# A change to a kernel

A Trainium2 kernel in raw Bass. Each change is traced through the code before it is run; then its result is given, and at the end why.

## The inputs

From the reference program:

~~~python
D_MODEL = 2048
BATCH = 1
SEQ = 256
DEPTH = 1
GRID_W = 64
N_MIXERS = 3
NORM_EPS = 1e-6
NEG_INF = -1e30
DA_HEADS = 8
DA_HEAD_DIM = 128
DA_WIDTH = DA_HEADS * 2 * DA_HEAD_DIM
DA_Q_BLOCK = 128
GLA_HEADS = 4
GLA_KEY_DIM = D_MODEL // 2
GLA_VAL_DIM = D_MODEL
GLA_DK = GLA_KEY_DIM // GLA_HEADS
GLA_DV = GLA_VAL_DIM // GLA_HEADS
GLA_GATE_RANK = 16
GLA_TAU = 16.0
GLA_CHUNK = 64
NA_HEADS = 64
NA_HEAD_DIM = 32
NA_WIDTH = NA_HEADS * NA_HEAD_DIM
NA_ROWS = 8
NA_COLS = 16
MOE_GROUPS = 4
MOE_EXPERTS_PER_GROUP = 8
MOE_EXPERTS = MOE_GROUPS * MOE_EXPERTS_PER_GROUP
MOE_TOP_K = 2
MOE_D_FF = 512
MOE_BLOCK = 128
kernel_name = "hybrid_diffattn_gla_natten_hmoe_encoder"
~~~

The reference program's inputs, by name, type and shape:

~~~text
x: float32 [1, 256, 2048]
c: float32 [1, 2048]
ada_w: float32 [1, 2048, 12288]
ada_b: float32 [1, 12288]
norm1_g: float32 [1, 2048]
norm2_g: float32 [1, 2048]
router_g_w: float32 [1, 2048, 4]
router_g_b: float32 [1, 4]
router_e_w: float32 [1, 2048, 32]
router_e_b: float32 [1, 32]
moe_w_gu: float32 [1, 32, 2048, 1024]
moe_w_d: float32 [1, 32, 512, 2048]
da_w_in: float32 [1, 2048, 6144]
da_w_out: float32 [1, 2048, 2048]
da_lam_q1: float32 [1, 128]
da_lam_k1: float32 [1, 128]
da_lam_q2: float32 [1, 128]
da_lam_k2: float32 [1, 128]
da_subln_g: float32 [1, 256]
gla_w_in: float32 [0, 2048, 6176]
gla_gate_w2_f: float32 [0, 16, 1024]
gla_gate_b_f: float32 [0, 1024]
gla_gate_w2_b: float32 [0, 16, 1024]
gla_gate_b_b: float32 [0, 1024]
gla_norm_g: float32 [0, 512]
gla_w_out: float32 [0, 2048, 2048]
na_w_in: float32 [0, 2048, 6144]
na_rpb: float32 [0, 64, 15, 31]
na_w_out: float32 [0, 2048, 2048]
final_g: float32 [2048]
~~~

## The kernel

This version passes the check below. Parts that the changes do not touch are left out, as marked.

~~~python
import math
from contextlib import ExitStack
import concourse.bass as bass
from concourse import mybir
P = 128
T = 256
TT = T // P
D = 2048
KT = D // P
HEADS, HD = 8, 128
VD = 2 * HD
EXPERTS, GROUPS, PER_GROUP = 32, 4, 8
# ... lines 13 to 23 left out
OUT_CH = 8
QKV_CH = 3 * HEADS
MOE_CH0 = QKV_CH + OUT_CH
ADA_BLK = 512
ADA_CH = 4
BIG = 1e30
class Chain:
    def __init__(self, engine, sem):
        self.engine, self.sem, self.base, self.n = engine, sem, 0, 0
# ... lines 33 to 37 left out
        self.before, self.per_turn = self.base + self.n, per_turn
        self.base, self.n = turn * per_turn + self.before, 0
    def end_loop(self, turns):
        assert self.n == self.per_turn, (self.n, self.per_turn)
        self.base, self.n = self.before + turns * self.per_turn, 0
def encoder_layer(nc, x, c, ada_w, ada_b, norm1_g, norm2_g, router_g_w, router_g_b, router_e_w, router_e_b,
# ... lines 44 to 46 left out
    ALU, ACT, AX = mybir.AluOpType, mybir.ActivationFunctionType, mybir.AxisListType
    X = AX.X
    ctx = ExitStack()
    with ctx:
        def sb(name, shape, dt=f32):
            return ctx.enter_context(nc.sbuf_tensor(name, shape, dt))
        def sem(name):
            return ctx.enter_context(nc.semaphore(name))
        ring = sb("ring", [P, RING, CH])
        ada_ring = sb("ada_ring", [P, ADA_CH, 2048])
        region_a = sb("region_a", [P, 4096])
        region_b = sb("region_b", [P, 4096])
        arena = sb("arena", [P, 6656])
        ident = sb("ident", [P, P])
        ones = sb("ones", [P, P])
        before = sb("before", [P, P])
# ... lines 63 to 71 left out
        stat = sb("stat", [P, 48])
        x_tok = region_a[:].rearrange("p (a d) -> p a d", a=TT)
        attn_t = region_a[:].rearrange("p (k t) -> p k t", k=KT)
        y_acc = x_tok
        h_t = region_b[:].rearrange("p (k t) -> p k t", k=KT)
        x_res = region_b[:].rearrange("p (a d) -> p a d", a=TT)
        x1_t = ada_ring[:, 0, 0:1024].rearrange("p (a k t) -> p a k t", a=2, k=2)
# ... lines 79 to 84 stand in the diff
        def carve(start, *shape):
            n = math.prod(shape)
            v = arena[:, start:start + n]
            if len(shape) == 2:
# ... lines 89 to 102 left out
        gate2 = carve(2048, D)
        sel = carve(4096, TT, QUAD, SLOTS)
        sel_w = carve(4352, TT, QUAD, SLOTS)
        sel_t = carve(4608, TT, P)
        hid_s = [carve(4864 + 128 * i, P) for i in range(4)]
        hid_t = carve(5376, FT, SLOTS)
# ... lines 109 to 114 stand in the diff
        chosen = rt[:, 136:200].rearrange("p (a n) -> p a n", a=TT)
        e_log, e_log2, e_hot1, e_hot2 = (rt[:, 200 + 16 * i:216 + 16 * i].rearrange("p (a n) -> p a n", a=TT)
                                         for i in range(4))
        g_hot, rt_exp_in = (rt[:, 264 + 8 * i:272 + 8 * i].rearrange("p (a n) -> p a n", a=TT) for i in range(2))
# ... lines 119 to 123 left out
        psum = ctx.enter_context(nc.psum_tensor("psum", [P, 8, 512], f32))
        B_Q, B_K, B_V, B_S, B_AT, B_O, B_MOD = 0, 1, 2, 3, 5, 6, 7
        EARLY_BANK = (B_Q, B_K, B_V, B_AT, B_O)
        B_LOGIT = 2
        B_G, B_GU, B_HT, B_D = 0, 4, 5, 6
        C_G, N1_G, N2_G, F_G, SUB_G, LAM = 0, 16, 32, 48, 64, 66
        SH1, SC1, G1, SH2, SC2, G2 = (KT * i for i in range(6))
        ssq, rstd = stat[:, 0:2], stat[:, 2:4]
        neg_max = stat[:, 4:8].rearrange("p (a b) -> p a b", a=2)
        den = stat[:, 8:12].rearrange("p (a b) -> p a b", a=2)
        rden = stat[:, 12:16].rearrange("p (a b) -> p a b", a=2)
        neg_lam = stat[:, 16:17]
        lam_tmp = stat[:, 17:21]
        osq, omid = stat[:, 21:23], stat[:, 23:25]
        ssq8 = stat[:, 26:42].rearrange("p (a b) -> p a b", a=2)
        w_loaded = [sem(f"w_loaded{i}") for i in range(RING)]
        w_used = sem("w_used")
        ada_loaded = [sem(f"ada_loaded{i}") for i in range(ADA_CH)]
        ada_used = sem("ada_used")
# ... lines 143 to 149 stand in the diff
        lam_prod, lam_summed, lam_exp = sem("lam_prod"), sem("lam_summed"), sem("lam_exp")
        x_squared, x_mean, x_root, x_scaled = map(sem, ("x_squared", "x_mean", "x_root", "x_scaled"))
        x_transposed, x_copied = sem("x_transposed"), sem("x_copied")
        mod_summed, mod_ready = sem("mod_summed"), sem("mod_ready")
        h_ready = sem("h_ready")
        qkv_ready = sem("qkv_ready")
        s_done, s_read, max_ready, e_done, a_ready = map(sem, ("s_done", "s_read", "max_ready", "e_done", "a_ready"))
        at_done, at_copied, o_done, o_squared, o_mean, o_root, o_rstd, o_normed, ot_done, ot_copied = map(
            sem, ("at_done", "at_copied", "o_done", "o_squared", "o_mean", "o_root", "o_rstd", "o_normed",
                  "ot_done", "ot_copied"))
# ... lines 160 to 176 stand in the diff
        def w_gu(e):
            return moe_w_gu[0, bass.ds(e, 1), :, :].rearrange("e (k p) n -> p (e k) n", p=P)
        def w_d(e):
# ... lines 180 to 182 left out
        def moe_slot(j):
            return (MOE_CH0 + j) % RING
        def moe_loads(m, j):
            return m + (MOE_CH0 + j) // RING + 1
        block = ctx.enter_context(nc.Block())
        @block.sync
        def _(sp):
# ... lines 190 to 202 left out
            def load_head(h, par):
                for j in range(3):
                    if not isinstance(h, int):
                        sp.wait_ge(w_used, h * 3 + (j - RING + 1))
                    sp.dma_start(slot16(3 * par + j), w_in[:, :, bass.ds(h * VD + D * j, VD)])\
                        .then_inc(w_loaded[3 * par + j], 16)
            sp.wait_ge(ada_used, 2 * ADA_CH)
# ... lines 210 to 239 left out
            for a in range(TT):
                sp.wait_ge(out_ready, a + 1)
                sp.dma_start(out[0, P * a:P * (a + 1), :], x_res[:, a, :]).then_inc(stored, 16)
            sp.wait_ge(stored, 16 * TT)
        @block.gpsimd
        def _(gp):
            step = Chain(gp, consts_step)
            nc.gpsimd.memset(ones[:], 1.0).then_inc(consts_ready, 1)
# ... lines 248 to 255 left out
            nc.gpsimd.iota(neg_dist, pattern=[[P, TT], [-1, T]], base=0, channel_multiplier=1,
                           allow_small_or_imprecise_dtypes=True).then_inc(dist_ready, 1)
            def load_ada(b, cols):
                for j in range(ADA_CH):
                    if not (isinstance(b, int) and b == 0):
                        gp.wait_ge(ada_used, b * ADA_CH + (j - ADA_CH + 1))
                    gp.dma_start(ada_ring[:, j, :].rearrange("p (k n) -> p k n", k=4),
                                 w_ada[:, 4 * j:4 * j + 4, bass.ds(cols, ADA_BLK)]).then_inc(ada_loaded[j], 16)
            load_ada(0, 0)
            load_ada(1, D)
            with gp.Fori(1, 4) as m:
                load_ada(m * 2, m * ADA_BLK)
                load_ada(m * 2 + 1, m * ADA_BLK + D)
            with gp.Fori(8, 24) as b:
                load_ada(b, b * ADA_BLK)
            gp.wait_ge(ada_used, 24 * ADA_CH)
            gp.wait_ge(mod_ready, 12)
            nc.gpsimd.tensor_tensor(diag, ident[:].unsqueeze(1).to_broadcast([P, KT, P]),
                                    mod[:, G1:G1 + KT].unsqueeze(2).to_broadcast([P, KT, P]), ALU.mult)\
                .then_inc(diag_ready, 1)
            gp.wait_ge(w_used, QKV_CH)
            gp.dma_start(x_res, x[0].rearrange("(a p) d -> p a d", p=P)).then_inc(x_again, 16)
            gp.wait_ge(gate_spread, 4)
            gp.wait_ge(mod_ready, 24)
# ... lines 280 to 287 stand in the diff
                .then_inc(diag_ready, 1)
        @block.tensor
        def _(pe):
            mm = nc.tensor.matmul
            pe.wait_ge(vecs_loaded, 160)
            pe.wait_ge(consts_ready, 4)
            nc.tensor.transpose(psum[:, B_MOD, 0:70], raw_vecs[0:70, :], ident[0:70, 0:70])\
                .then_inc(vecs_transposed, 1)
            nc.tensor.transpose(psum[:, B_MOD, 128:224], raw_adab[0:96, :], ident[0:96, 0:96])\
                .then_inc(vecs_transposed, 1)
            pe.wait_ge(lam_prod, 1)
            mm(psum[:, B_O, 0:2], ones[:], lam_tmp[:, 0:2], start=True, stop=True).then_inc(lam_summed, 1)
            def sum_mod(b, par):
                pe.wait_ge(ada_used, b * ADA_CH + ADA_CH)
                if isinstance(b, int) and b == 0:
                    pe.wait_ge(cols_ready, 2)
                else:
                    pe.wait_ge(mod_ready, b)
                for j in range(4):
                    last = mm(psum[:, B_MOD, 4 * par + j:4 * par + j + 1], acc[:, par, P * j:P * (j + 1)],
                              ones[:, 0:1], start=True, stop=True)
                last.then_inc(mod_summed, 1)
            sum_mod(0, 0)
            for r in range(8):
# ... lines 312 to 315 left out
                for k in (2 * r, 2 * r + 1):
                    for a in range(TT):
                        at = (k % 2) * T + a * P
                        last = nc.tensor.transpose(psum[:, r % 4, at:at + P], x_tok[:, a, P * k:P * (k + 1)], ident[:])
                last.then_inc(x_transposed, 1)
            sum_mod(1, 1)
            def scores(h, par):
                pe.wait_ge(qkv_ready, h * 3 + 2)
                for a in range(TT):
                    if not (isinstance(h, int) and h == 0):
                        pe.wait_ge(s_read, h * 2 + (a - 1))
                    for i in range(2):
                        last = mm(psum[:, B_S + a, T * i:T * (i + 1)], q_t[:, par, i, P * a:P * (a + 1)],
                                  k_t[:, par, i, :], start=True, stop=True)
                    last.then_inc(s_done, 1)
            def transpose_probs(h):
# ... lines 332 to 335 left out
                for a in range(TT):
                    pe.wait_ge(a_ready, h * 2 + (a + 1))
                    for kk in range(TT):
                        at = (TT * a + kk) * P
                        last = nc.tensor.transpose(psum[:, B_AT, at:at + P], prob[:, a, 0, P * kk:P * (kk + 1)],
                                                   ident[:])
                last.then_inc(at_done, 1)
            def attend(h, par):
# ... lines 344 to 348 left out
                for a in range(TT):
                    for kk in range(TT):
                        last = mm(psum[:, B_O, VD * a:VD * (a + 1)], prob_t[:, a, kk, :], v_tok[:, par, kk, :],
                                  start=kk == 0, stop=kk == TT - 1)
                last.then_inc(o_done, 1)
            def transpose_out(h):
                for a in range(TT):
                    pe.wait_ge(o_normed, h * 2 + (a + 1))
                    for half in range(2):
                        at = half * T + a * P
                        last = nc.tensor.transpose(psum[:, B_AT, at:at + P], o_norm[:, a, P * half:P * (half + 1)],
                                                   ident[:])
                last.then_inc(ot_done, 1)
            def qk_product(h, par, j):
                s = 3 * par + j
                pe.wait_ge(w_loaded[s], w_turn(h, par))
                pe.wait_ge(qkv_ready, h * 3 + (j - 2))
                for i in range(2):
                    for k in range(KT):
                        last = mm(psum[:, B_Q + j, T * i:T * (i + 1)], slot16(s)[:, k, P * i:P * (i + 1)],
                                  h_t[:, k, :], start=k == 0, stop=k == KT - 1)
                last.then_inc(w_used, 1)
            def v_product(h, par):
                s = 3 * par + 2
                pe.wait_ge(w_loaded[s], w_turn(h, par))
                pe.wait_ge(qkv_ready, h * 3)
                for a in range(TT):
                    for k in range(KT):
                        last = mm(psum[:, B_V, VD * a:VD * (a + 1)], h_t[:, k, P * a:P * (a + 1)],
                                  slot16(s)[:, k, :], start=k == 0, stop=k == KT - 1)
# ... lines 379 to 393 stand in the diff
                    pe.wait_ge(w_loaded[n], 16)
                for a in range(2):
                    for k in range(4 * m, 4 * m + 4):
                        w, h = slot16(n), h_t[:, k, :]
                        lhs, rhs = (h[:, P * a:P * (a + 1)], w[:, k, :]) if n == 2 else (w[:, k, P * a:P * (a + 1)], h)
                        last = mm(psum[:, EARLY_BANK[n], T * a:T * (a + 1)], lhs, rhs, start=k == 0 and a == 0,
                                  stop=k == KT - 1, skip_group_check=True)
                if m == 3:
                    last.then_inc(w_used, 1)
            for m in range(3):
                pe.wait_ge(h_ready, m + 1)
                for n in range(5):
                    quarter(n, m)
                    if n == 1:
                        sum_mod(2 * m + 2, 0)
                sum_mod(2 * m + 3, 1)
            pe.wait_ge(h_ready, 4)
            for n in range(4):
                quarter(n, 3)
            scores(0, 0)
# ... lines 414 to 438 stand in the diff
                pe.wait_ge(x1_ready, ch + 1)
                if ch >= 2:
                    pe.wait_ge(x1_copied, ch - 1)
                for k in range(2):
                    for a in range(TT):
                        at = k * T + a * P
                        cols = VD * ch + P * k
                        last = nc.tensor.transpose(psum[:, ch % 2, at:at + P], x_res[:, a, cols:cols + P], ident[:])
                last.then_inc(x1_transposed, 1)
            def add_logits(ch):
                pe.wait_ge(x1_copied, ch + 1)
                if ch == 0:
                    pe.wait_ge(router_scaled, 1)
                for a in range(TT):
                    for k in range(2):
                        last = mm(psum[:, B_LOGIT, 36 * a:36 * (a + 1)], x1_t[:, ch % 2, k, P * a:P * (a + 1)],
                                  router_wa[:, 2 * ch + k, :], start=ch == 0 and a == 0 and k == 0,
                                  stop=ch == OUT_CH - 1 and k == 1, skip_group_check=True)
                last.then_inc(logits_added, 1)
            for ch in range(OUT_CH):
# ... lines 459 to 462 left out
                for a in range(TT):
                    for k in range(KT):
                        last = mm(psum[:, 3 + ch % 4, VD * a:VD * (a + 1)], attn_t[:, k, P * a:P * (a + 1)],
                                  slot16(n % RING)[:, k, :], start=k == 0, stop=k == KT - 1)
                last.then_inc(w_used, 1)
                if ch == 0:
# ... lines 469 to 476 stand in the diff
                    for k in range(KT):
                        last = mm(psum[:, B_MOD, 0:36], mod[:, SH2 + k:SH2 + k + 1].to_broadcast([P, P]),
                                  router_w[:, k, :], start=k == 0, stop=k == KT - 1)
                    last.then_inc(bias_spread, 1)
# ... lines 481 to 487 left out
            pe.wait_ge(assigned, 1)
            mm(psum[:, B_HT, 0:32], before[:], chosen[:, 0, :], start=True, stop=True)
            mm(psum[:, B_HT, 32:64], before[:], chosen[:, 1, :], start=True, stop=False)
# ... lines 491 to 496 stand in the diff
                    pe.wait_ge(ht_copied, g * QUAD)
                for a in range(TT):
# ... lines 499 to 518 stand in the diff
                        if j == 0 and not (first and i == 0):
                            pe.wait_ge(hid_ready, m)
                        for kk in range(4):
                            k = 4 * j + kk
                            for n in range(4):
                                last = mm(psum[32 * n:32 * n + 32, B_GU, 0:256].rearrange("p (a b) -> p a b", a=2),
                                          x_items[:, k, SLOTS * i:SLOTS * (i + 1)], w[:, kk, :, n, :],
                                          start=k == 0, stop=k == KT - 1)
                        if j < 3:
                            last.then_inc(w_used, 1)
                    last.then_inc(w_used, 1)
                    pe.wait_ge(hid_ready, m + 1)
                    if i == 0:
                        pe.wait_ge(selt_copied, g + 1)
                    nc.tensor.transpose(psum[:, B_HT, 0:P], hid_s[3], ident[:]).then_inc(ht_done, 1)
                    pe.wait_ge(ht_copied, m + 1)
                    if not (first and i < 2):
                        pe.wait_ge(o_act, m * 2 - 2)
                        pe.wait_ge(o_dve, m * 2 - 2)
                    for j in (4, 5):
# ... lines 539 to 541 left out
                        for kk in range(2):
                            k = 2 * (j - 4) + kk
                            for n in range(4):
                                last = mm(psum[32 * n:32 * n + 32, B_D + i % 2, :], hid_t[:, k, :], w[:, kk, n, :],
                                          start=k == 0, stop=k == FT - 1)
                        last.then_inc(w_used, 1)
                pe.wait_ge(o_act, g * 2 * QUAD + 2 * QUAD)
                pe.wait_ge(o_dve, g * 2 * QUAD + 2 * QUAD)
# ... lines 550 to 556 stand in the diff
            with pe.Fori(1, MAIN) as g:
                moe_group(g)
            pe.wait_ge(tables_ready, 1)
            extra_groups = pe.value_load(extra_i[0:1, EXTRA:EXTRA + 1], min_val=0, max_val=EXTRA // QUAD)
            with pe.Fori(0, EXTRA // QUAD) as g:
# ... lines 562 to 572 stand in the diff
            act.wait_ge(cols_ready, 1)
            A(silu_c[:], vcols[:, C_G:C_G + KT], ACT.Exp, scale=-1.0).then_inc(silu_exp, 1)
            act.wait_ge(lam_summed, 1)
            A(lam_tmp[:, 2:4], psum[:, B_O, 0:2], ACT.Exp).then_inc(lam_exp, 1)
            act.wait_ge(x_loaded, 16)
            for a in range(TT):
                A(region_b[:, D * a:D * (a + 1)], x_tok[:, a, :], ACT.Square,
                  accum_out=ssq[:, a:a + 1]).then_inc(x_squared, 1)
            act.wait_ge(x_mean, 1)
            A(rstd, rstd, ACT.Sqrt).then_inc(x_root, 1)
            for r in range(8):
                act.wait_ge(x_transposed, r + 1)
                A(region_b[:, 512 * r:512 * (r + 1)], psum[:, r % 4, :], ACT.Copy).then_inc(x_copied, 1)
            def exps(h):
                for a in range(TT):
                    act.wait_ge(max_ready, h * 2 + (a + 1))
                    for i in range(2):
                        A(prob[:, a, i, :], prob[:, a, i, :], ACT.Exp, bias=neg_max[:, a, i:i + 1],
                          accum_out=den[:, a, i:i + 1]).then_inc(e_done, 1)
            def copy_qkv(h, par, j):
                dst = (q_t, k_t, v_tok)[j][:, par, :, :].rearrange("p a b -> p (a b)")
                act.wait_ge(w_used, h * 3 + (j + 1))
                early = isinstance(h, int) and h == 1 and j < 2
                A(dst, psum[:, EARLY_BANK[3 + j] if early else B_Q + j, :], ACT.Copy, scale=HD ** -0.5 if j == 0 else 1.0).then_inc(qkv_ready, 1)
            def copy_probs(h):
                act.wait_ge(at_done, h + 1)
                A(prob_t.rearrange("p a b c -> p (a b c)"), psum[:, B_AT, :], ACT.Copy).then_inc(at_copied, 1)
            def norm_out(h):
                act.wait_ge(o_done, h + 1)
                for a in range(TT):
                    A(o_norm[:, a, :], psum[:, B_O, VD * a:VD * (a + 1)], ACT.Square,
                      accum_out=osq[:, a:a + 1]).then_inc(o_squared, 1)
                act.wait_ge(o_mean, h + 1)
                A(omid, omid, ACT.Sqrt).then_inc(o_root, 1)
                act.wait_ge(o_rstd, h + 1)
                for a in range(TT):
                    A(o_norm[:, a, :], psum[:, B_O, VD * a:VD * (a + 1)], ACT.Copy,
                      scale=omid[:, a:a + 1]).then_inc(o_normed, 1)
            def copy_out(h):
                act.wait_ge(ot_done, h + 1)
                for half in range(2):
                    A(attn_t[:, bass.ds(h * 2 + half, 1), :].rearrange("p a b -> p (a b)"),
                      psum[:, B_AT, T * half:T * (half + 1)], ACT.Copy,
                      scale=vcols[:, SUB_G + half:SUB_G + half + 1]).then_inc(ot_copied, 1)
            def head(h, par):
                exps(h - 1)
                copy_qkv(h, par, 0)
                copy_probs(h - 1)
                copy_qkv(h, par, 1)
                norm_out(h - 1)
                copy_qkv(h, par, 2)
                copy_out(h - 1)
# ... lines 625 to 632 left out
            norm_out(0)
            copy_out(0)
            with act.Fori(1, HEADS // 2) as pair:
# ... lines 636 to 647 stand in the diff
                    if ch + a:
                        act.wait_ge(x1_squared, TT * ch + a)
                    A(junk, x_res[:, a, VD * ch:VD * (ch + 1)], ACT.Square,
                      accum_out=ssq8[:, a, ch:ch + 1]).then_inc(x1_squared, 1)
                if ch == 0:
                    for n, b in enumerate((0, 1, B_LOGIT, B_MOD)):
                        act.wait_ge(gate_spread, 5 + n)
                        A(gate2[:, 512 * n:512 * (n + 1)], psum[:, b, :], ACT.Copy).then_inc(gate_ready, 1)
                act.wait_ge(x1_transposed, ch + 1)
                if ch >= 2:
                    act.wait_ge(logits_added, ch - 1)
                A(x1_t[:, ch % 2, :, :].rearrange("p k t -> p (k t)"), psum[:, ch % 2, :], ACT.Copy)\
                    .then_inc(x1_copied, 1)
            act.wait_ge(x1_mean, 1)
            A(rstd, rstd, ACT.Sqrt).then_inc(x1_root, 1)
            act.wait_ge(shifted, 1)
# ... lines 664 to 669 stand in the diff
                for i in range(QUAD):
                    m = g * QUAD + i
                    act.wait_ge(w_used, m * RING + (MOE_CH0 + 4))
                    A(hid_s[0], psum[:, B_GU, 0:P], ACT.Exp, scale=-1.0).then_inc(gate_exp, 1)
                    act.wait_ge(ht_done, m + 1)
                    A(hid_t.rearrange("p a b -> p (a b)"), psum[:, B_HT, 0:P], ACT.Copy).then_inc(ht_copied, 1)
                    act.wait_ge(w_used, m * RING + (MOE_CH0 + 6))
                    for n in (0, 1):
                        A(o_items[32 * i:32 * i + 32, 512 * n:512 * (n + 1)],
                          psum[32 * n:32 * n + 32, B_D + i % 2, :], ACT.Copy).then_inc(o_act, 1)
            with act.Fori(0, MAIN) as g:
                moe_group(g)
            act.wait_ge(tables_ready, 1)
            extra_groups = act.value_load(extra_i[0:1, EXTRA:EXTRA + 1], min_val=0, max_val=EXTRA // QUAD)
            with act.Fori(0, EXTRA // QUAD) as g:
# ... lines 685 to 698 stand in the diff
            v.tensor_copy(adab[:], psum[:, B_MOD, 128:224]).then_inc(cols_ready, 1)
            dve.wait_ge(cols_ready, 1)
            v.tensor_tensor(lam_tmp[:, 0:2], vcols[:, LAM:LAM + 2], vcols[:, LAM + 2:LAM + 4], ALU.mult)\
# ... lines 702 to 708 left out
            dve.wait_ge(dist_ready, 1)
# ... lines 710 to 714 left out
            def ada_chunk(b, par, j):
                dve.wait_ge(ada_loaded[j], b * 16 + 16)
                if j == 0 and not (isinstance(b, int) and b < 2):
                    dve.wait_ge(mod_summed, b - 1)
                for kk in range(4):
                    k = 4 * j + kk
                    w = ada_ring[:, j, ADA_BLK * kk:ADA_BLK * (kk + 1)]
                    if k == 0:
                        ins = v.tensor_scalar(acc[:, par, :], w, silu_c[:, k:k + 1], None, ALU.mult)
                    else:
                        ins = v.scalar_tensor_tensor(out=acc[:, par, :], in0=w, scalar=silu_c[:, k:k + 1],
                                                     in1=acc[:, par, :], op0=ALU.mult, op1=ALU.add)
                    if kk < 3:
                        step.link(ins)
                ins.then_inc(ada_used, 1)
                dve.wait_ge(ada_used, b * ADA_CH + (j + 1))
            def keep_mod(b, par, col):
                dve.wait_ge(mod_summed, b + 1)
                v.tensor_tensor(mod[:, bass.ds(col, 4)], psum[:, B_MOD, 4 * par:4 * par + 4],
                                adab[:, bass.ds(col, 4)], ALU.add).then_inc(mod_ready, 1)
            def early_col(b):
                return (b % 2) * SC1 + (b // 2) * 4
            def make_h(m):
                dve.wait_ge(mod_ready, 2 * m + 2)
# ... lines 739 to 741 left out
                for k in range(4 * m, 4 * m + 4):
                    last = v.tensor_scalar(h_t[:, k, :], h_t[:, k, :], a1[:, k:k + 1], mod[:, SH1 + k:SH1 + k + 1],
# ... lines 744 to 748 left out
            v.tensor_scalar(rstd, ssq, 1.0 / D, EPS, ALU.mult, ALU.add).then_inc(x_mean, 1)
            dve.wait_ge(x_root, 1)
            step.link(v.reciprocal(rstd, rstd))
            for a in range(TT):
                v.tensor_scalar(x_tok[:, a, :], x_tok[:, a, :], rstd[:, a:a + 1], None, ALU.mult).then_inc(x_scaled, 1)
            for b in range(1, 8):
                for j in range(ADA_CH):
                    ada_chunk(b, b % 2, j)
                    if j == 0:
                        keep_mod(b - 1, (b - 1) % 2, early_col(b - 1))
# ... lines 759 to 762 left out
            keep_mod(7, 1, early_col(7))
            make_h(3)
            def add_bias(h):
                step.link(v.tensor_scalar(neg_dist, neg_dist, 0.5, None, ALU.mult))
                for a in range(TT):
                    dve.wait_ge(s_done, h * 2 + (a + 1))
                    if a == 0 and not (isinstance(h, int) and h == 0):
                        dve.wait_ge(at_done, h)
                    v.tensor_tensor(prob[:, a, :, :], psum[:, B_S + a, :].rearrange("p (i k) -> p i k", i=2),
                                    neg_dist[:, a:a + 1, :].to_broadcast([P, 2, T]), ALU.add).then_inc(s_read, 1)
                    dve.wait_ge(s_read, h * 2 + (a + 1))
                    v.reduce_max(neg_max[:, a, :], prob[:, a, :, :], X, negate=True).then_inc(max_ready, 1)
            def combine(h):
                for a in range(TT):
                    dve.wait_ge(e_done, h * 4 + (2 * a + 2))
                    step.link(v.reciprocal(rden[:, a, :], den[:, a, :]))
                    step.link(v.tensor_tensor(rden[:, a, 1:2], rden[:, a, 1:2], neg_lam, ALU.mult))
                    step.link(v.tensor_scalar(prob[:, a, 0, :], prob[:, a, 0, :], rden[:, a, 0:1], None, ALU.mult))
                    v.scalar_tensor_tensor(out=prob[:, a, 0, :], in0=prob[:, a, 1, :], scalar=rden[:, a, 1:2],
                                           in1=prob[:, a, 0, :], op0=ALU.mult, op1=ALU.add).then_inc(a_ready, 1)
            def out_rstd(h):
                dve.wait_ge(o_squared, h * 2 + 2)
# ... lines 785 to 802 stand in the diff
            ada_chunk(9, 1, 0)
            ada_chunk(9, 1, 1)
            add_bias(0)
            ada_chunk(9, 1, 2)
# ... lines 807 to 828 stand in the diff
            out_rstd(HEADS - 1)
            dve.wait_ge(router_loaded, 64)
            v.tensor_tensor(router_wa, router_w[:], a2[:].unsqueeze(2).to_broadcast([P, KT, 36]), ALU.mult)\
                .then_inc(router_scaled, 1)
            dve.wait_ge(gate_ready, 4)
            dve.wait_ge(x_again, 16)
            for ch in range(OUT_CH):
                cols = slice(VD * ch, VD * (ch + 1))
                dve.wait_ge(w_used, QKV_CH + ch + 1)
                if ch:
                    dve.wait_ge(x1_ready, ch)
                v.tensor_tensor(y_tmp, psum[:, 3 + ch % 4, :].rearrange("p (a n) -> p a n", a=TT),
                                gate1[:, cols].unsqueeze(1).to_broadcast([P, TT, VD]), ALU.mult).then_inc(y_read, 1)
                dve.wait_ge(y_read, ch + 1)
                v.tensor_tensor(x_res[:, :, cols], x_res[:, :, cols], y_tmp, ALU.add).then_inc(x1_ready, 1)
                if ch == 2:
                    dve.wait_ge(bias_spread, 1)
                    step.link(v.tensor_tensor(router_b[:], router_b[:], psum[:, B_MOD, 0:36], ALU.add))
            dve.wait_ge(x1_squared, OUT_CH * TT)
            step.link(v.reduce_sum(ssq, ssq8, X))
            v.tensor_scalar(rstd, ssq, 1.0 / D, EPS, ALU.mult, ALU.add).then_inc(x1_mean, 1)
            dve.wait_ge(x1_root, 1)
            step.link(v.reciprocal(rstd, rstd))
            dve.wait_ge(logits_added, OUT_CH)
# ... lines 853 to 904 left out
            n_over, counts, first, upto = rt_n
# ... lines 906 to 944 left out
            def moe_group(g, first_group=False):
# ... lines 946 to 955 left out
                for a in range(TT):
                    ins = v.tensor_scalar(sel[:, a, :, :], sel[:, a, :, :], rstd[:, a:a + 1], None, ALU.mult)
# ... lines 958 to 960 left out
                for q in range(4):
                    ks = slice(4 * q, 4 * q + 4)
                    dve.wait_ge(gathered, g * 4 + (q + 1))
                    step.link(v.tensor_tensor(x_items[:, ks, :],
                                              psum[:, B_G + q, :].rearrange("p (k s) -> p k s", k=4),
                                              a2[:, ks].unsqueeze(2).to_broadcast([P, 4, P]), ALU.mult))
                    v.tensor_tensor(x_items[:, ks, :], x_items[:, ks, :],
                                    mod[:, SH2 + 4 * q:SH2 + 4 * q + 4].unsqueeze(2).to_broadcast([P, 4, P]), ALU.add)\
                        .then_inc(items_ready, 1)
                for i in range(QUAD):
                    m = g * QUAD + i
                    dve.wait_ge(gate_exp, m + 1)
                    step.link(v.tensor_scalar_add(hid_s[1], hid_s[0], 1.0))
                    step.link(v.reciprocal(hid_s[2], hid_s[1]))
                    step.link(v.tensor_tensor(hid_s[1], hid_s[2], psum[:, B_GU, 0:P], ALU.mult))
                    v.tensor_tensor(hid_s[3], hid_s[1], psum[:, B_GU, P:2 * P], ALU.mult).then_inc(hid_ready, 1)
                    dve.wait_ge(w_used, m * RING + (MOE_CH0 + 6))
                    for n in (2, 3):
                        v.tensor_copy(o_items[32 * i:32 * i + 32, 512 * n:512 * (n + 1)],
                                      psum[32 * n:32 * n + 32, B_D + i % 2, :]).then_inc(o_dve, 1)
# ... lines 981 to 992 stand in the diff
            moe_group(0, first_group=True)
            per_group = 2 * TT + 1 + 4 + 3 * QUAD
            with dve.Fori(1, MAIN) as g:
                step.start_loop(g - 1, per_group)
                moe_group(g)
            step.end_loop(MAIN - 1)
            extra_groups = dve.value_load(extra_i[0:1, EXTRA:EXTRA + 1], min_val=0, max_val=EXTRA // QUAD)
            with dve.Fori(0, EXTRA // QUAD) as g:
                with dve.If(g < extra_groups):
                    step.start_loop(g, per_group)
# ... lines 1003 to 1024 stand in the diff
def kernel(**inputs):
    import numpy as _np
    import concourse.bacc as _bacc
    from concourse import mybir as _mybir
# ... lines 1029 to 1039 left out
~~~

## The check

Each version is built for the chip and then run in the instruction-level simulator with its race detector on. The run must end, and the outputs must be finite and agree with the reference within bounds. A version can fail by a data race, a semaphore race, a deadlock, NaN or inf, wrong values, a read of memory that it has not written, or a refusal by the build. The simulator fills memory that was never written with NaN and refuses most reads of bytes that still belong to an earlier tile. The race detector takes semaphore waits and drains, with what follows from them, as order. Queue order serves between TensorE's matmuls and transposes, except in the row-tile case below; on another engine it does not order a compute instruction's write after an earlier compute instruction's read, whatever the distance. It also counts as data races, when nothing orders them, two engines on one PSUM bank and 32-partition quadrant, reads included; two matmuls from different row tiles of one tiling mode into one bank and quadrant; and two Pool instructions in which different Q7 cores both read or both write the same 16 partitions, the cores being counted from each operand's start partition. A wait on an engine's compute instruction covers its earlier compute instructions. Most reads of SBUF or PSUM bytes last written under another tensor's name are refused, padding included.

## Change 1, to the kernel above

~~~diff
--- before.py
+++ after.py
@@ -79,6 +79,7 @@
         router_wa = ada_ring[:, 0, 1024:1600].rearrange("p (k n) -> p k n", k=KT)
         over = [ada_ring[:, 1, 512 * i:512 * (i + 1)].rearrange("p (a b) -> p a b", a=EXTRA) for i in range(3)]
         junk = ada_ring[:, 1, 1536:1792]
+        final_gain = ada_ring[:, 0, :]
         x_items = ada_ring[:, 2, :].rearrange("p (k s) -> p k s", k=KT)
         diag = ada_ring[:, 3, :].rearrange("p (k s) -> p k s", k=KT)
         gate1 = ada_ring[:, 2, :]
@@ -109,6 +110,7 @@
         y_tmp = carve(5504, TT, T)
         rank1 = carve(6016, TT, ITEMS)
         weight = carve(6112, TT, ITEMS)
+        y_part = [ada_ring[:, 1, 512 * i:512 * (i + 1)] for i in range(2)]
         rt = carve(6208, 448)
         logits = rt[:, 0:72].rearrange("p (a n) -> p a n", a=TT)
         by_group = rt[:, 72:136].rearrange("p (a n) -> p a n", a=TT * GROUPS)
@@ -143,7 +145,7 @@
         vecs_loaded, x_loaded, router_loaded, x_again = map(sem, ("vecs_loaded", "x_loaded", "router_loaded",
                                                                   "x_again"))
         consts_step, consts_ready = sem("consts_step"), sem("consts_ready")
-        dist_ready = sem("dist_ready")
+        dist_ready, spare_ready = sem("dist_ready"), sem("spare_ready")
         dve_step, act_step = sem("dve_step"), sem("act_step")
         vecs_transposed, cols_ready = sem("vecs_transposed"), sem("cols_ready")
         silu_exp, silu_ready = sem("silu_exp"), sem("silu_ready")
@@ -160,17 +162,17 @@
         diag_ready, gate_spread, gate_ready = sem("diag_ready"), sem("gate_spread"), sem("gate_ready")
         y_read, x1_ready, x1_squared = sem("y_read"), sem("x1_ready"), sem("x1_squared")
         x1_mean, x1_root = sem("x1_mean"), sem("x1_root")
-        x1_transposed, x1_copied, logits_added, router_scaled, bias_spread, y_zeroed = map(
-            sem, ("x1_transposed", "x1_copied", "logits_added", "router_scaled", "bias_spread", "y_zeroed"))
+        x1_transposed, x1_copied, logits_added, router_scaled, bias_spread, y_started = map(
+            sem, ("x1_transposed", "x1_copied", "logits_added", "router_scaled", "bias_spread", "y_started"))
         shifted, route_exp, assigned, ranked, tables_ready = map(
             sem, ("shifted", "route_exp", "assigned", "ranked", "tables_ready"))
         sel_ready, selt_done, selt_copied, gathered, items_ready = map(
             sem, ("sel_ready", "selt_done", "selt_copied", "gathered", "items_ready"))
-        gu_done, gate_exp, hid_ready, ht_done, ht_copied, d_done, o_dve, o_act, y_done, y_added = map(
-            sem, ("gu_done", "gate_exp", "hid_ready", "ht_done", "ht_copied", "d_done", "o_dve", "o_act",
-                  "y_done", "y_added"))
-        x2_ready, x2_squared, x2_mean, x2_root, fin_spread, out_ready, stored, fin_step = map(
-            sem, ("x2_ready", "x2_squared", "x2_mean", "x2_root", "fin_spread", "out_ready", "stored", "fin_step"))
+        gu_done, gate_exp, hid_ready, ht_done, ht_copied, o_dve, o_act, y_done, y_taken, y_added = map(
+            sem, ("gu_done", "gate_exp", "hid_ready", "ht_done", "ht_copied", "o_dve", "o_act",
+                  "y_done", "y_taken", "y_added"))
+        x2_ready, x2_squared, x2_mean, x2_root, out_ready, stored, fin_step = map(
+            sem, ("x2_ready", "x2_squared", "x2_mean", "x2_root", "out_ready", "stored", "fin_step"))
         w_in = da_w_in[0].rearrange("(k p) n -> p k n", p=P)
         w_out = da_w_out[0].rearrange("(k p) n -> p k n", p=P)
         w_ada = ada_w[0].rearrange("(k p) n -> p k n", p=P)
@@ -280,8 +282,6 @@
             nc.gpsimd.tensor_tensor(diag, ident[:].unsqueeze(1).to_broadcast([P, KT, P]),
                                     mod[:, G2:G2 + KT].unsqueeze(2).to_broadcast([P, KT, P]), ALU.mult)\
                 .then_inc(diag_ready, 1)
-            gp.wait_ge(w_used, MOE_CH0)
-            nc.gpsimd.memset(region_a[:], 0.0).then_inc(y_zeroed, 1)
             gp.wait_ge(gate_spread, 8)
             nc.gpsimd.tensor_tensor(diag, ident[:].unsqueeze(1).to_broadcast([P, KT, P]),
                                     vcols[:, F_G:F_G + KT].unsqueeze(2).to_broadcast([P, KT, P]), ALU.mult)\
@@ -379,15 +379,17 @@
                 last.then_inc(w_used, 1)
             def w_turn(h, par):
                 return 16 if isinstance(h, int) else (h - par) * 8 + 16
-            def head(h, par):
+            def head(h, par, b, third=False):
                 scores(h - 1, 1 - par)
                 qk_product(h, par, 0)
-                sum_mod(h * 2 + 7, 1)
+                sum_mod(*b(0))
                 transpose_probs(h - 1)
                 qk_product(h, par, 1)
-                sum_mod(h * 2 + 8, 0)
+                sum_mod(*b(1))
                 attend(h - 1, 1 - par)
                 v_product(h, par)
+                if third:
+                    sum_mod(*b(2))
                 transpose_out(h - 1)
             def quarter(n, m):
                 if m == 0:
@@ -414,25 +416,28 @@
             quarter(4, 3)
             sum_mod(8, 0)
             v_product(1, 1)
-            sum_mod(9, 1)
             transpose_probs(0)
             attend(0, 0)
             transpose_out(0)
-            sum_mod(10, 0)
-            with pe.Fori(1, HEADS // 2) as pair:
-                head(pair * 2, 0)
-                head(pair * 2 + 1, 1)
+            with pe.Fori(1, 3) as pair:
+                head(pair * 2, 0, lambda i: (pair * 4 + (5 + i), (1 + i) % 2))
+                head(pair * 2 + 1, 1, lambda i: (pair * 4 + (7 + i), (1 + i) % 2))
+            head(6, 0, lambda i: (17 + i, (17 + i) % 2), third=True)
+            head(7, 1, lambda i: (20 + i, (20 + i) % 2), third=True)
             last_head = HEADS - 1
             scores(last_head, 1)
             sum_mod(23, 1)
             pe.wait_ge(diag_ready, 1)
             pe.wait_ge(qkv_ready, QKV_CH)
-            pe.wait_ge(mod_ready, 24)
-            for n, b in enumerate((B_Q, B_K, B_V, B_MOD)):
+            def spread_diag(n, b):
                 mm(psum[:, b, :], ones[:], diag[:, 4 * n:4 * n + 4, :].rearrange("p a b -> p (a b)"),
                    start=True, stop=True).then_inc(gate_spread, 1)
+            for n, b in enumerate((B_Q, B_K, B_V)):
+                spread_diag(n, b)
             transpose_probs(last_head)
             attend(last_head, 1)
+            pe.wait_ge(mod_ready, 24)
+            spread_diag(3, B_MOD)
             transpose_out(last_head)
             pe.wait_ge(ot_copied, 2 * HEADS)
             def transpose_x1(ch):
@@ -469,8 +474,7 @@
                     pe.wait_ge(gate_ready, 4)
                     pe.wait_ge(diag_ready, 2)
                     for i, b in enumerate((0, 1, B_LOGIT, B_MOD)):
-                        mm(psum[:, b, :], ones[:], diag[:, 4 * i:4 * i + 4, :].rearrange("p a b -> p (a b)"),
-                           start=True, stop=True).then_inc(gate_spread, 1)
+                        spread_diag(i, b)
                 if ch == 1:
                     pe.wait_ge(gate_ready, 8)
                     pe.wait_ge(router_loaded, 64)
@@ -491,6 +495,9 @@
             mm(psum[:, B_HT, 32:64], ones[:], chosen[:, 0, :], start=False, stop=True)
             mm(psum[:, B_HT, 64:96], ones[:], chosen[:, 0, :], start=True, stop=False)
             mm(psum[:, B_HT, 64:96], ones[:], chosen[:, 1, :], start=False, stop=True).then_inc(ranked, 1)
+            pe.wait_ge(diag_ready, 3)
+            for n in range(4):
+                spread_diag(n, B_G + n)
             def moe_group(g, first=False):
                 pe.wait_ge(sel_ready, g + 1)
                 if not first:
@@ -499,20 +506,25 @@
                     last = nc.tensor.transpose(psum[:, B_HT, P * a:P * (a + 1)],
                                                sel_w[:, a, :, :].rearrange("p a b -> p (a b)"), ident[:])
                 last.then_inc(selt_done, 1)
-                if not first:
-                    pe.wait_ge(y_added, g * 8)
-                for q in range(4):
+                if first:
+                    pe.wait_ge(gate_ready, 12)
+                else:
+                    pe.wait_ge(y_taken, g * 8)
+                def gather(q):
                     for kk in range(4):
                         for a in range(TT):
                             k = 4 * q + kk
                             last = mm(psum[:, B_G + q, P * kk:P * (kk + 1)], x_res[:, a, P * k:P * (k + 1)],
                                       sel[:, a, :, :].rearrange("p a b -> p (a b)"), start=a == 0, stop=a == TT - 1)
                     last.then_inc(gathered, 1)
+                gather(0)
                 for i in range(QUAD):
                     m = g * QUAD + i
                     for j in range(4):
                         s = moe_slot(j)
                         w = ring[:, s, :].rearrange("p (k two n f) -> p k two n f", k=4, two=2, n=4)
+                        if i == 0 and j < 3:
+                            gather(j + 1)
                         pe.wait_ge(w_loaded[s], moe_loads(m, j) * 16)
                         if i == 0:
                             pe.wait_ge(items_ready, g * 4 + (j + 1))
@@ -550,7 +562,7 @@
                 for a in range(TT):
                     for n in range(4):
                         if a:
-                            pe.wait_ge(y_added, g * 8 + (n + 1))
+                            pe.wait_ge(y_taken, g * 8 + (n + 1))
                         mm(psum[:, B_G + n, :], sel_t[:, a, :], o_items[:, 512 * n:512 * (n + 1)],
                            start=True, stop=True).then_inc(y_done, 1)
             moe_group(0, first=True)
@@ -562,11 +574,6 @@
                 with pe.If(g < extra_groups):
                     moe_group(g + MAIN)
                 pe.end_ifs()
-            pe.wait_ge(diag_ready, 3)
-            for n in range(4):
-                last = mm(psum[:, B_GU + n, :], ones[:], diag[:, 4 * n:4 * n + 4, :].rearrange("p a b -> p (a b)"),
-                          start=True, stop=True)
-            last.then_inc(fin_spread, 1)
         @block.scalar
         def _(act):
             A = nc.scalar.activation
@@ -636,12 +643,15 @@
                 head(pair * 2, 0)
                 head(pair * 2 + 1, 1)
             exps(HEADS - 1)
-            for n, b in enumerate((B_Q, B_K, B_V, B_MOD)):
+            def keep_gate1(n, b):
                 act.wait_ge(gate_spread, n + 1)
                 A(gate1[:, 512 * n:512 * (n + 1)], psum[:, b, :], ACT.Copy).then_inc(gate_ready, 1)
+            for n, b in enumerate((B_Q, B_K, B_V)):
+                keep_gate1(n, b)
             copy_probs(HEADS - 1)
             norm_out(HEADS - 1)
             copy_out(HEADS - 1)
+            keep_gate1(3, B_MOD)
             for ch in range(OUT_CH):
                 act.wait_ge(x1_ready, ch + 1)
                 for a in range(TT):
@@ -664,6 +674,10 @@
             A(rt_exp_in, rt_exp_in, ACT.Exp).then_inc(route_exp, 1)
             act.wait_ge(shifted, 2)
             A(rt_gap, rt_gap, ACT.Exp).then_inc(route_exp, 1)
+            for n in range(4):
+                act.wait_ge(gate_spread, 9 + n)
+                A(final_gain[:, 512 * n:512 * (n + 1)], psum[:, B_G + n, :], ACT.Copy).then_inc(gate_ready, 1)
+            A(region_a[:], region_b[:], ACT.Copy).then_inc(y_started, 1)
             def moe_group(g):
                 act.wait_ge(selt_done, g + 1)
                 A(sel_t.rearrange("p a b -> p (a b)"), psum[:, B_HT, 0:T], ACT.Copy).then_inc(selt_copied, 1)
@@ -685,14 +699,17 @@
                 with act.If(g < extra_groups):
                     moe_group(g + MAIN)
                 act.end_ifs()
+            act.wait_ge(spare_ready, 1)
+            A(stat[:, 44:45], stat[:, 43:44], ACT.Sqrt).then_inc(act_step, 1)
+            act.wait_ge(x2_ready, 1)
+            A(x_res[:, 0, :], y_acc[:, 0, :], ACT.Square, accum_out=ssq[:, 0:1]).then_inc(x2_squared, 1)
             for a in range(TT):
-                act.wait_ge(x2_ready, a + 1)
-                A(y_acc[:, a, :], x_res[:, a, :], ACT.Square, accum_out=ssq[:, a:a + 1]).then_inc(x2_squared, 1)
                 act.wait_ge(x2_mean, a + 1)
                 A(rstd[:, a:a + 1], rstd[:, a:a + 1], ACT.Sqrt).then_inc(x2_root, 1)
         @block.vector
         def _(dve):
             v = nc.vector
+            v.memset(stat[:, 42:45], 1.0).then_inc(spare_ready, 1)
             step = Chain(dve, dve_step)
             dve.wait_ge(vecs_transposed, 2)
             v.tensor_copy(vcols[:], psum[:, B_MOD, 0:70]).then_inc(cols_ready, 1)
@@ -785,18 +802,22 @@
                 v.tensor_scalar(omid, osq, 1.0 / VD, EPS, ALU.mult, ALU.add).then_inc(o_mean, 1)
                 dve.wait_ge(o_root, h + 1)
                 v.reciprocal(omid, omid).then_inc(o_rstd, 1)
-            def head(h):
-                b = h * 2 + 8
+            def head(h, b, par, third=False, late=False):
                 add_bias(h - 1)
-                ada_chunk(b, 0, 0)
-                ada_chunk(b, 0, 1)
+                if late:
+                    keep_mod(b - 2, par, b * 4 - 8)
+                ada_chunk(b, par, 0)
+                ada_chunk(b, par, 1)
                 combine(h - 1)
-                ada_chunk(b, 0, 2)
-                ada_chunk(b, 0, 3)
-                keep_mod(b - 1, 1, b * 4 - 4)
+                ada_chunk(b, par, 2)
+                ada_chunk(b, par, 3)
+                keep_mod(b - 1, 1 - par, b * 4 - 4)
                 for j in range(ADA_CH):
-                    ada_chunk(b + 1, 1, j)
-                keep_mod(b, 0, b * 4)
+                    ada_chunk(b + 1, 1 - par, j)
+                keep_mod(b, par, b * 4)
+                if third:
+                    for j in range(ADA_CH):
+                        ada_chunk(b + 2, par, j)
                 out_rstd(h - 1)
             for j in range(ADA_CH):
                 ada_chunk(8, 0, j)
@@ -807,22 +828,19 @@
             combine(0)
             ada_chunk(9, 1, 3)
             keep_mod(8, 0, 32)
-            for j in range(ADA_CH):
-                ada_chunk(10, 0, j)
             out_rstd(0)
-            keep_mod(9, 1, 36)
-            for j in range(ADA_CH):
-                ada_chunk(11, 1, j)
-            keep_mod(10, 0, 40)
             per_head = 8 * 3 + 1 + 3 * TT
-            with dve.Fori(1, HEADS // 2) as pair:
+            with dve.Fori(1, 3) as pair:
                 step.start_loop(pair - 1, 2 * per_head)
-                head(pair * 2)
-                head(pair * 2 + 1)
-            step.end_loop(HEADS // 2 - 1)
+                head(pair * 2, pair * 4 + 6, 0)
+                head(pair * 2 + 1, pair * 4 + 8, 0)
+            step.end_loop(2)
+            head(6, 18, 0, third=True)
+            head(7, 21, 1, third=True, late=True)
             add_bias(HEADS - 1)
+            keep_mod(22, 0, 88)
+            combine(HEADS - 1)
             keep_mod(23, 1, 92)
-            combine(HEADS - 1)
             dve.wait_ge(mod_ready, 24)
             step.link(v.scalar_tensor_tensor(out=a2[:], in0=mod[:, SC2:SC2 + KT], scalar=1.0,
                                              in1=vcols[:, N2_G:N2_G + KT], op0=ALU.add, op1=ALU.mult))
@@ -981,12 +999,18 @@
                     if first_group and i == 2:
                         plan_further_items()
                 if first_group:
-                    dve.wait_ge(y_zeroed, 1)
+                    dve.wait_ge(y_started, 1)
                 for a in range(TT):
                     for n in range(4):
-                        dve.wait_ge(y_done, g * 8 + (4 * a + n + 1))
+                        at = 4 * a + n
                         cols = slice(512 * n, 512 * (n + 1))
-                        v.tensor_tensor(y_acc[:, a, cols], y_acc[:, a, cols], psum[:, B_G + n, :], ALU.add)\
+                        dve.wait_ge(y_done, g * 8 + (at + 1))
+                        if at >= 2:
+                            dve.wait_ge(y_added, g * 8 + (at - 1))
+                        v.tensor_tensor(y_part[at % 2], psum[:, B_G + n, :], gate2[:, cols], ALU.mult)\
+                            .then_inc(y_taken, 1)
+                        dve.wait_ge(y_taken, g * 8 + (at + 1))
+                        v.tensor_tensor(y_acc[:, a, cols], y_acc[:, a, cols], y_part[at % 2], ALU.add)\
                             .then_inc(y_added, 1)
                 dve.wait_ge(y_added, g * 8 + 8)
                 v.memset(stat[:, 42:43], 0.0)
@@ -1003,22 +1027,23 @@
                     moe_group(g + MAIN)
                 dve.end_ifs()
             step.end_loop(0)
+            v.memset(stat[:, 42:43], 0.0).then_inc(x2_ready, 1)
+            v.tensor_tensor(x_res[:, 1, :], y_acc[:, 1, :], y_acc[:, 1, :], ALU.mult).then_inc(fin_step, 1)
+            dve.wait_ge(fin_step, 1)
+            v.reduce_sum(ssq[:, 1:2], x_res[:, 1, :], X).then_inc(fin_step, 1)
             for a in range(TT):
-                v.tensor_tensor(y_acc[:, a, :], y_acc[:, a, :], gate2, ALU.mult).then_inc(fin_step, 1)
-                dve.wait_ge(fin_step, 3 * a + 1)
-                v.tensor_tensor(x_res[:, a, :], x_res[:, a, :], y_acc[:, a, :], ALU.add).then_inc(x2_ready, 1)
-                dve.wait_ge(x2_squared, a + 1)
+                if a == 0:
+                    dve.wait_ge(x2_squared, 1)
+                else:
+                    dve.wait_ge(fin_step, 2)
                 v.tensor_scalar(rstd[:, a:a + 1], ssq[:, a:a + 1], 1.0 / D, EPS, ALU.mult, ALU.add)\
                     .then_inc(x2_mean, 1)
+            for a in range(TT):
                 dve.wait_ge(x2_root, a + 1)
                 v.reciprocal(rstd[:, a:a + 1], rstd[:, a:a + 1]).then_inc(fin_step, 1)
-                dve.wait_ge(fin_step, 3 * a + 2)
-                v.tensor_scalar(x_res[:, a, :], x_res[:, a, :], rstd[:, a:a + 1], None, ALU.mult).then_inc(fin_step, 1)
-                dve.wait_ge(fin_step, 3 * a + 3)
-                dve.wait_ge(fin_spread, 1)
-                v.tensor_tensor(x_res[:, a, :], x_res[:, a, :],
-                                psum[:, B_GU:B_GU + 4, :].rearrange("p a b -> p (a b)"), ALU.mult)\
-                    .then_inc(out_ready, 1)
+                dve.wait_ge(fin_step, a + 3)
+                v.scalar_tensor_tensor(out=x_res[:, a, :], in0=y_acc[:, a, :], scalar=rstd[:, a:a + 1],
+                                       in1=final_gain, op0=ALU.mult, op1=ALU.mult).then_inc(out_ready, 1)
 _INS = ['x', 'c', 'ada_w', 'ada_b', 'norm1_g', 'norm2_g', 'router_g_w', 'router_g_b', 'router_e_w', 'router_e_b',
         'moe_w_gu', 'moe_w_d', 'da_w_in', 'da_w_out', 'da_lam_q1', 'da_lam_k1', 'da_lam_q2', 'da_lam_k2',
         'da_subln_g', 'final_g']
~~~

### Trace

1. Hunks in order.
 - Views: `final_gain = ada_ring[:, 0, :]` lies over x1_t and router_wa; `y_part` is ada_ring[:, 1, 0:1024], over most of `over`.
 - Semaphores: spare_ready, y_started and y_taken arrive; y_zeroed, d_done and fin_spread go.
 - Pool: the memset of region_a and its wait go.
 - PE head: takes a function `b`, with an optional third sum_mod. The pair loop becomes `pe.Fori(1, 3)` plus `head(6, 0, ...)` and `head(7, 1, ...)` with Python ints.
 - PE gates: spread_diag; the B_MOD spread moves after attend.
 - PE MoE: the final_g spread moves before it, into banks 0..3; the gathers interleave with the products; y_taken replaces y_added in the bank waits.
 - ACT: keep_gate1, final_gain copy, region_a from region_b, a spare Sqrt, one Square.
 - DVE: a memset of stat 42:45, head with b/par/third/late, a gated y accumulation, a new final norm.

2. Semaphore removals. The Pool memset waited `w_used >= MOE_CH0` so that attn_t was consumed. The new writer of region_a is ACT, after `act.wait_ge(shifted, 2)`. DVE raises shifted after `logits_added` reached 8, and add_logits(7) follows all output products on PE, whose queue order serves. ACT also passed `x1_ready` 8, so region_b is final. DVE waits `y_started` before its first add. The replacement carries the order.

3. DVE modulation blocks by hand. Block 9 is chunked in the prologue. head(2) has b = 10: chunks 10 and 11, keeps 9 and 10. head(5) has b = 16: chunks 16 and 17, keeps 15 and 16. head(6) has b = 18: chunks 18, 19, 20, keeps 17 and 18. head(7) has b = 21, late: keeps 19 (column 76), 20 (column 80), 21 (column 84), chunks 21, 22, 23. Then keeps 22 (88) and 23 (92). Every block is kept once, with parity b % 2.

4. PE sums. pair = 1: 9, 10 and 11, 12; pair = 2: 13, 14 and 15, 16; head 6: 17, 18, 19; head 7: 20, 21, 22; then 23. Could it deadlock? sum 19 needs `mod_ready >= 19`, raised by keep 18, which DVE issues before chunk 20; chunk 20 needs `mod_summed >= 19`, which sum 18 gives. sum 20 needs keep 19, which follows add_bias(6), and scores(6) precedes it on PE. No cycle appears.

5. Does the int form of h change anything in head(6) and head(7)? `scores` and sum_mod compare with 0 only. But `def w_turn(h, par): return 16 if isinstance(h, int) else (h - par) * 8 + 16` is used in `qk_product` and `v_product`. For the loop trips: h = 2, par 0 gives 32; h = 3, par 1 gives 32; h = 4 gives 48. For heads 0 and 1 the int answer 16 is right, being the first load of the slot. Head 6, par 0 needs 6 * 8 + 16 = 64, the fourth load of slots 0, 1 and 2; it now gets 16. Head 7 needs (7 - 1) * 8 + 16 = 64 on slots 3, 4 and 5, and also gets 16.

6. Is the missing order supplied elsewhere? The loads are `sp.dma_start(slot16(3 * par + j), ...).then_inc(w_loaded[3 * par + j], 16)`, gated by w_used so that earlier reads of the slot are over. Their completion is announced only by w_loaded. In qk_product(6, 0, 0) the wait `pe.wait_ge(w_loaded[s], ...)` with 16 was met at head 0. The other wait, `qkv_ready >= h * 3 + (j - 2)` = 16, comes from ACT copies that depend on earlier products, not on this DMA. sum_mod waits concern ada_ring. The Trainium skill's DMA page says that only the full completion increment shows that data has landed; 16 here speaks for the first load only. So PE's reads of ring slot 0 and the DMA write of head 6's weights into it are unordered. The same holds for slots 1 to 5 in heads 6 and 7.

7. Remaining places: final_gain. ACT writes after PE's last reads of x1_t and router_wa (logits done). Banks 0..3 get the spread after `assigned`, then gate_spread reaches 12; ACT copies to `gate_ready` 12 and PE waits 12 before the first gather. Counts agree: 4, 8, 12. The spread's diag was rewritten by Pool after gate_spread 8, guarded by `diag_ready` 3.

8. Gathers. gather(j + 1) precedes the items_ready wait j + 1, and DVE needs only gather(j) for that item, so progress holds. Banks 0..3 are free by `y_taken >= g * 8`.

9. y_part. at = 2 waits y_added g * 8 + 1, the add that read slot 0; at = 7 waits g * 8 + 6, for slot 1; the next group follows `y_added` g * 8 + 8. The tables in `over` are planned at i == 2, and the y_done wait follows the later hid_ready. Whether the extra groups read `over` again lies in omitted lines.

10. Final norm. fin_step runs 1, 2, then 3 and 4, and the waits `a + 3` match. The Square of tile 0 is awaited through x2_squared before x_res[:, 0] is overwritten. stat 43 is written before `spare_ready`. The new memset of stat 42:43 follows the last group's memset of that cell with no completion wait visible between; whether the detector counts two such DVE writes is not settled by the stated rules. It would come much later than step 6, and in the same class.

11. Weighing: the ring-slot finding of steps 5 and 6 does not hang on timing, since no wait links the DMA of heads 6 and 7 to the products that read it. It is met first, in the attention part. Stale weights would also give wrong numbers, but the race detector should report the unordered access first. The forecast is a data race on the ring slots of head 6.

Verdict before the run: it fails with a data race (chance of passing: 4 in 100).

### Result

The version failed with a data race.

~~~text
RaceCondition: Single-core race (core 0)
READ(ring) without proper synchronization with prior op WRITE(ring) that updates w_loaded0 to 64, but this READ only waited on w_loaded0 >= 48. The prior op is SDMA packets on HWDGE queue of SP (qSPDynamicHW) engines 0,1,2,3,4,5,6,7,8,9,10,11,12,13,14,15 (#33 on engine 0).
Prior Instruction I-90 :  SP DMACopy out=[dt.float32@ring_set:[[24576, 128], [256, 16], [1, 256]], R64[SP_bcreg0_lo:SP_bcreg0_hi]] in=[dt.float32@in_da_w_in_dram_set:R[SP_tmp_88][[6144, 128], [786432, 16], [1, 256]], R64[SP_bcreg0_lo:SP_bcreg0_hi]] queue=qSPDynamicHW mode=Copy oob_is_err=True cce_op=AluOpType.bypass single_packet=False ant_dge_precooked=True  update:S[w_loaded0]+=16
Current Instruction I-1351 :  PE Matmult wait:S[qkv_ready]>=16 out=[dt.float32@psum_set:[[4096, 128], [1, 256]]] in=[dt.float32@region_b_set:[[4096, 128], [1, 256]], dt.float32@ring_set:[[24576, 128], [1, 128]]] start_tensor_calc=True stop_tensor_calc=False tile_size=(128, 128) tile_position=(0, 0) 
~~~

## Why change 1 failed

Another version passed the same check. Against the failing version:

~~~diff
--- before.py
+++ after.py
@@ -378,7 +378,7 @@
                                   slot16(s)[:, k, :], start=k == 0, stop=k == KT - 1)
                 last.then_inc(w_used, 1)
             def w_turn(h, par):
-                return 16 if isinstance(h, int) else (h - par) * 8 + 16
+                return (h - par) * 8 + 16
             def head(h, par, b, third=False):
                 scores(h - 1, 1 - par)
                 qk_product(h, par, 0)
@@ -1027,7 +1027,7 @@
                     moe_group(g + MAIN)
                 dve.end_ifs()
             step.end_loop(0)
-            v.memset(stat[:, 42:43], 0.0).then_inc(x2_ready, 1)
+            v.memset(stat[:, 45:46], 0.0).then_inc(x2_ready, 1)
             v.tensor_tensor(x_res[:, 1, :], y_acc[:, 1, :], y_acc[:, 1, :], ALU.mult).then_inc(fin_step, 1)
             dve.wait_ge(fin_step, 1)
             v.reduce_sum(ssq[:, 1:2], x_res[:, 1, :], X).then_inc(fin_step, 1)
~~~

The message reports a read of `ring` by PE that nothing orders after the weight DMA. The cause is `return 16 if isinstance(h, int) else (h - par) * 8 + 16` in `w_turn`, met by the new calls `head(6, 0, ...)` and `head(7, 1, ...)`.

Heads 6 and 7 used to run inside `pe.Fori(1, HEADS // 2)`, where `pair * 2` is no Python int. Head 6 then waited for 6 * 8 + 16 = 64. Peeled out of the loop, it waits for 16, which the first load had already met.

Slot 0 is loaded for heads 0, 2, 4 and 6, so `w_loaded0` goes 16, 32, 48, 64. PE's strongest earlier wait on it was head 4's, 48, the number in the message. The remaining wait of I-1351, `qkv_ready` >= 16, is 6 * 3 + (0 - 2) and does not follow from that DMA.

Hunk 1 of the repair, `return (h - par) * 8 + 16`, gives 16 for heads 0 and 1 and 64 for heads 6 and 7. It restores the wait and so cures the fault.

A chip is exposed too: by the Trainium skill's page on DMA bandwidth and descriptors, data has landed only once the full completion increment has arrived, so PE could multiply by head 4's weights or a mixture. Not run.

The trace in hindsight. The forecast was right. Steps 5 and 6 decided it: the int branch of `w_turn` gives head 6 the value 16 instead of 64, and `qkv_ready` at 16 does not cover the load. The message confirms 64, the `qkv_ready` wait at 16 and slot 0, and its 48 is step 5's own value for h = 4.

Recounted: block keeps 17 to 23, the sums of heads 6 and 7, the `y_added` waits, and `fin_step` 1 to 4.

Steps 2 and 7 rest partly on the left-out lines that raise `shifted`. The message names head 6's slot 0 only; slots 1 to 5 follow from the same arithmetic. The failing run stopped before the places that steps 9 and 10 doubt. The repaired version passed with `y_part` and `over` unchanged, so step 9's doubt led to no failure in the check. Step 10's doubt stays open: hunk 2 of the repair moves that memset to `stat[:, 45:46]`, and the message says nothing of `stat`.

To carry over. When loop iterations are peeled into calls with Python ints, check every helper that branches on `isinstance(h, int)`, and recompute its wait values for the peeled trips against how many loads the slot has had by then.
